# A change to a kernel

A Trainium2 kernel in raw Bass. Each change is traced through the code before it is run; then its result is given, and at the end why.

## The inputs

From the reference program:

~~~python
D_MODEL = 1024
BATCH = 1
SEQ = 512
DEPTH = 1
GRID_W = 64
CTX_LEN = 256
EPS = 1e-6
N_MOD = 6
SSD_EXPAND = 2
D_SSD = SSD_EXPAND * D_MODEL
SSD_HEADDIM = 64
SSD_HEADS = D_SSD // SSD_HEADDIM
SSD_GROUPS = 4
SSD_HPG = SSD_HEADS // SSD_GROUPS
SSD_STATE = 128
SSD_CONV = 3
SSD_CHUNK = 128
D_BC = SSD_GROUPS * SSD_STATE
D_XBC = D_SSD + 2 * D_BC
DT_MIN = 1e-3
DT_MAX = 1e-1
ATT_HEADS = 16
ATT_KV_HEADS = 4
ATT_GROUP = ATT_HEADS // ATT_KV_HEADS
ATT_HEADDIM = 64
WINDOW = 128
ATT_BLOCK = 128
D_Q = ATT_HEADS * ATT_HEADDIM
D_KV = ATT_KV_HEADS * ATT_HEADDIM
ROPE_BASE = 10000.0
D_FF = 2816
FFN_CONV = 3
N_BRANCH = 2
Z0 = 0
XBC0 = Z0 + D_SSD
DT0 = XBC0 + D_XBC
Q0 = DT0 + 2 * SSD_HEADS
K0 = Q0 + D_Q
V0 = K0 + D_KV
G0 = V0 + D_KV
D_IN = G0 + N_BRANCH * D_MODEL
DEPTH_2 = 4
N_MIXERS = 3
N_SGU_LAYERS = (DEPTH_2 + 2) // 3
N_RWKV_LAYERS = (DEPTH_2 + 1) // 3
N_MLA_LAYERS = DEPTH_2 // 3
RMS_EPS = 1e-6
SGU_WIDTH = 2 * D_MODEL
SGU_CHUNK = 128
SGU_GROUPS = 8
MLA_ROPE = 64
def setup_inputs(seed=0):
    out = dict(first_inputs(seed))
    for name, value in second_inputs(seed + 1).items():
        if name != "x":
            out[name + "_2"] = value
    return out
def setup_inputs(seed=0):
    import zlib
    import numpy as np
    out = dict(_drawn_inputs(seed))
    spreads = {}
    factors = {'ctx': 3.501,
     'b_mod': 4.769,
     'norm1_g': 3.985,
     'norm2_g': 3.273,
     'ssd_conv_b': 8.0,
     'ssd_d': 26.944,
     'ssd_norm_g': 6.044,
     'att_sink': 8.0,
     'ffn_conv_b': 8.0,
     'ctx_2': 4.617,
     'c_ctx_2': 2.815,
     'sgu_gain_2': 8.0,
     'sgu_b_s_2': 8.0,
     'rwkv_w_lora1_2': 4.47,
     'rwkv_w_lora2_2': 4.64,
     'rwkv_a0_2': 8.0,
     'rwkv_k_k_2': 8.0,
     'rwkv_k_a_2': 8.0,
     'rwkv_ln_gain_2': 8.0,
     'rwkv_ln_bias_2': 8.0,
     'mla_q_norm_2': 8.0,
     'mla_kv_norm_2': 8.0,
     'mla_w_uq_2': 3.778,
     'mla_qk_gain_q_2': 8.0,
     'mla_qk_gain_k_2': 8.0}
    for name, (base, spread) in spreads.items():
        noise = np.random.default_rng([zlib.crc32(name.encode()), seed]).standard_normal(out[name].shape)
        drawn = base * np.exp(spread * noise) if base else spread * noise
        out[name] = __import__('jax').numpy.asarray(drawn.astype(out[name].dtype))
    for name, factor in factors.items():
        out[name] = (out[name] * factor).astype(out[name].dtype)
    return out
~~~

## The kernel

This version passes the check below. Parts that the changes do not touch are left out, as marked.

~~~python
from contextlib import ExitStack
import concourse.bass as bass
import numpy as np
from concourse import mybir
from concourse.alu_op_type import AluOpType as ALU
F32 = mybir.dt.float32
ACT = mybir.ActivationFunctionType
AX = mybir.AxisListType
P = 128
D = 1024
KD = D // P
TL, TC = 512, 256
T = TL + TC
NT = T // P
EPS = 1e-6
D_SSD, SSD_HEADS, SSD_P, GROUPS, STATE = 2048, 32, 64, 4, 128
D_BC = GROUPS * STATE
D_XBC = D_SSD + 2 * D_BC
KX, KS = D_XBC // P, D_SSD // P
# ... lines 20 to 30 left out
KG = SGU_W // P
RH, RW = 16, 64
CH = 64
BLK = 32
NBLK = 2 * T // CH
NC = T // CH
# ... lines 37 to 40 left out
GRID_W, ROPE_BASE = 64, 10000.0
# ... lines 42 to 66 left out
A_XL = A_SMALL + 512
A_XC = A_XL + KD * TL
# ... lines 69 to 72 left out
A_END = 53200
# ... lines 74 to 79 left out
def rope_tables():
    t = np.arange(TL)
    row, col = (t // GRID_W).astype(np.float32), (t % GRID_W).astype(np.float32)
# ... lines 83 to 116 left out
def prepare(inp):
    g = {n: np.asarray(v) for n, v in inp.items()}
    rows = lambda v: np.broadcast_to(v.reshape(1, -1), (P, v.size))
    half = lambda v: np.concatenate([v, v]).reshape(P, 1)
    w_in = g["w_in"][0]
    vec = {
# ... lines 123 to 187 left out
    both = lambda w: tiles(np.concatenate([w[0], w[1]], 1))
# ... lines 189 to 200 left out
    both = lambda w: np.concatenate([w[0::2], w[1::2]], 3).reshape(MH // 2, P, -1)
# ... lines 202 to 209 left out
class Chip:
    def __init__(self, nc, dram, ctx):
        self.nc, self.dram, self.ctx = nc, dram, ctx
        self.sbuf = ctx.enter_context(nc.sbuf_tensor("sbuf", [P, A_END], F32))
        self.psum = ctx.enter_context(nc.psum_tensor("psum", [P, 8, 512], F32))
        self.stage_done, self.loads_issued = self.lasting("stage_done"), self.lasting("loads_issued")
        self.slot_landed = [self.lasting(f"slot_landed{u}") for u in range(2)]
        self.slot_used = [self.lasting(f"slot_used{u}") for u in range(2)]
        self.n_tiles = 0
        self.n_stages, self.n_sems = 0, [0, 0]
        self.joining = False
# ... lines 221 to 228 left out
    def sem(self, name):
        turn = self.n_stages % 2
# ... lines 231 to 246 left out
    def bank(self, b, n=512, at=0):
        return self.psum[:, b, at:at + n]
    def vec(self, name, col=0, n=None):
        off, w = VOFF[name]
        return self.sbuf[:, A_VEC + off + col:A_VEC + off + col + (w - col if n is None else n)]
# ... lines 252 to 266 left out
class Weights:
    def __init__(self, chip, name, n, words):
        self.chip, self.dram, self.n, self.words = chip, chip.dram[name], n, words
        self.first = chip.n_tiles
        chip.n_tiles += n
# ... lines 272 to 275 left out
    def load(self, sp):
# ... lines 277 to 286 left out
    def used(self, u):
# ... lines 288 to 302 left out
    def __init__(self, chip):
        self.chip, self.nc = chip, chip.nc
        self.index = chip.begin_stage()
# ... lines 306 to 315 left out
class Joined:
    def __init__(self, chip, make):
        self.index = chip.begin_stage()
        chip.joining = True
        self.parts = make()
        chip.joining = False
    def sync(self, sp):
        for part in self.parts:
            part.sync(sp)
    def tensor(self, pe):
        for part in self.parts:
            part.tensor(pe)
    def scalar(self, act):
        for part in self.parts:
            part.scalar(act)
    def vector(self, dve):
        for part in self.parts:
            part.vector(dve)
    def gpsimd(self, pool):
        for part in self.parts:
            part.gpsimd(pool)
class Inputs(Stage):
    def __init__(self, chip):
        super().__init__(chip)
        self.here = chip.sem("inputs_here")
    def sync(self, sp):
        c, d = self.chip, self.chip.dram
        for at, name in ((A_VEC, "vec"), (A_CONST, "const"), (A_XL, "x_in"), (A_XC, "ctx1_in")):
# ... lines 344 to 354 left out
class LoadContext(Stage):
    def __init__(self, chip):
        super().__init__(chip)
        self.here = chip.lasting("context_here")
    def sync(self, sp):
        sp.wait_ge(self.chip.stage_done, 4 * self.index)
        sp.dma_start(self.chip.view(A_XC, KD * TC), self.chip.dram["ctx2_in"]).then_inc(self.here, 16)
class NewContext(Stage):
    def __init__(self, chip, load):
        super().__init__(chip)
        self.here = load.here
# ... lines 366 to 373 left out
class Modulation(Stage):
    def __init__(self, chip, weights, n, conds, bias, out_at):
        super().__init__(chip)
        self.w = Weights(chip, weights, n, 4 * D)
        self.n, self.conds, self.bias = n, conds, bias
        self.out = chip.view(out_at, 4 * n, 2)
        self.cond = chip.view(A_SMALL, KD, 2)
        self.rows = chip.view(A_WORK, n, 512)[0:2]
        self.cond_ready, self.copied, self.turned = (chip.sem(weights + s) for s in ("_cond", "_copied", "_turned"))
    def sync(self, sp):
        self.w.load(sp)
    def scalar(self, act):
        a = self.nc.scalar
        for n, name in enumerate(self.conds):
            a.activation(self.cond[:, :, n], self.chip.vec(name), ACT.Silu).then_inc(self.cond_ready, 1)
        act.sem_inc(self.copied, 2)
        def body(i, u):
            self.w.summed(act, i, u)
            a.activation(one(self.rows, 2 * i + u), self.chip.bank(u)[0:2], ACT.Copy).then_inc(self.copied, 1)
        pairs(act, self.n, body)
    def tensor(self, pe):
        t = self.nc.tensor
        pe.wait_ge(self.cond_ready, 2)
        def body(i, u):
# ... lines 398 to 400 left out
            products(self.nc, self.chip.bank(u)[0:2], [(self.cond[:, k], w[:, k]) for k in range(KD)]).then_inc(self.w.used(u), 1)
# ... lines 402 to 412 left out
class SideModulation:
# ... lines 414 to 418 left out
    def __init__(self, chip):
        self.chip, self.nc = chip, chip.nc
        self.slot = [chip.view(SIDE + b * D, D) for b in range(self.SLOTS)]
        self.rows = chip.view(SIDE + self.SLOTS * D, 3, D)
        self.banks = chip.psum[:, 6:8].rearrange("p b w -> p (b w)")
        self.sums = chip.view(A_SIDE, self.SLOTS, 2)
        self.out = chip.view(A_MOD1, 2 * KD + self.FIRST + self.LATER, 2)
        self.landed = [chip.lasting(f"side_landed{b}") for b in range(self.SLOTS)]
        self.used = [chip.lasting(f"side_used{b}") for b in range(self.SLOTS)]
        self.rows_in, self.rows_ready = chip.lasting("side_rows_in"), chip.lasting("side_rows_ready")
    def rows_of(self, pool):
        pool.dma_start(self.rows.rearrange("p c k -> p (c k)"), self.chip.dram["cond_rows"]).then_inc(self.rows_in, 16)
    def silu(self, act, host):
        act.wait_ge(self.rows_in, 16 * host + 16)
        self.nc.scalar.activation(self.rows, self.rows, ACT.Silu).then_inc(self.rows_ready, 1)
    def start(self, dve, host):
        if host == 0:
            for s in self.used:
                dve.sem_inc(s, 1)
        dve.wait_ge(self.rows_ready, host + 1)
    def plan(self, host, i, u):
        uses, block = [0] * self.SLOTS, {"first": 0, "later": self.FIRST}
        for steps, turns, kinds in self.HOSTS[:host]:
            for slots, kind in zip(steps, kinds):
                block[kind] += turns * len(slots)
                for b in slots:
                    uses[b] += turns
        steps, _, kinds = self.HOSTS[host]
        turn = steps[0] + steps[1]
        kind = kinds[u]
        before = len(steps[0]) if u == 1 else 0
        earlier = before if kinds[0] == kind else 0
        per_turn = sum(len(s) for s, k in zip(steps, kinds) if k == kind)
        for n, b in enumerate(steps[u]):
            yield b, i * turn.count(b) + (uses[b] + turn[:before + n].count(b)), i * per_turn + (block[kind] + earlier + n), kind
    def load(self, pool, host, i, u):
        for b, uses, block, kind in self.plan(host, i, u):
            src = self.chip.dram["w_side"][bass.ds(block, 1)].rearrange("o p k -> (o p) k")
            pool.wait_ge(self.used[b], uses + 1)
            pool.dma_start(self.slot[b], src).then_inc(self.landed[b], 16)
    def reduce(self, dve, host, i, u, junk=None):
        v = self.nc.vector
        junk = self.banks if junk is None else junk
        for b, uses, block, kind in self.plan(host, i, u):
# ... lines 463 to 465 left out
            for n, c in enumerate(conds):
                last = v.tensor_tensor_reduce(junk, self.slot[b], self.rows[:, c], 1.0, 0.0, ALU.mult, ALU.add,
# ... lines 468 to 470 left out
            last.then_inc(self.used[b], 1)
            dve.drain()
            n = len(conds)
# ... lines 474 to 482 stand in the diff
        self.rows = rows or [[(n, m)] for n, (k, t) in enumerate(self.sizes) for m in range(k)]
        self.order = [pair for row in self.rows for pair in row]
        self.last = [max(at for at, (j, m) in enumerate(self.order) if j == n) for n in range(len(jobs))]
        self.banks = banks or range(len(jobs))
        self.squares, self.rms, self.inv = [], [], []
        at = work
        for n, (k, t) in enumerate(self.sizes):
            if few:
                self.rms.append(chip.view(few["roots"][n], t))
# ... lines 492 to 497 left out
        self.factor = [chip.view(A_SMALL + 128 * turn + 32 * n, k) for n, (k, t) in enumerate(self.sizes)]
        self.busy, self.junk = 8, 7
        self.middle = None
        if host:
            host.norm = self
            self.junk = 6
    def row_done(self, eng, n, m):
        if n == 0:
            eng.wait_ge(self.scaled, m + 1)
    def square(self, row, n, m):
        if self.few:
            k, t = self.sizes[n]
            return self.chip.view(self.few["slots"][row % 2] + (0, self.sizes[0][1])[n], t)
        return self.squares[n][:, m]
    def sums_done(self, eng, n):
        eng.wait_ge(self.summed, 1 + sum(last < self.last[n] for last in self.last))
# ... lines 514 to 519 stand in the diff
            k, t = self.sizes[n]
            pe.wait_ge(self.squared, at + 1)
            first = all(j != n for j, _ in self.order[:at])
            last = self.nc.tensor.matmul(self.chip.bank(self.banks[n], t), self.chip.const("ones"), self.square(r, n, m),
                                         start=first, stop=at == self.last[n])
            if at == self.last[n]:
                last.then_inc(self.summed, 1)
            at += 1
        if self.few and r + 2 < len(self.rows):
            last.then_inc(self.taken, 1)
    def scalar(self, act):
# ... lines 531 to 542 stand in the diff
        for n, (k, t) in enumerate(self.sizes):
            self.sums_done(act, n)
            a.activation(self.rms[n], self.chip.bank(self.banks[n], t), ACT.Sqrt, scale=1.0 / (k * P), bias=EPS).then_inc(self.rooted, 1)
        done = 0
        for n, job, i, cols, _ in self.pieces():
            done += 1
            if job.get("shift") is not None:
                act.wait_ge(self.scaled, done)
                a.activation(job["out"][:, i, cols], job["out"][:, i, cols], ACT.Identity, bias=job["shift"][:, i:i + 1]).then_inc(self.shifted, 1)
    def pieces(self):
        for n, (k, t) in enumerate(self.sizes):
            blocks = self.blocks if n == 0 else 1
            for b in range(blocks):
# ... lines 556 to 564 stand in the diff
    def vector(self, dve):
        v = self.nc.vector
        for job, factor in zip(self.jobs, self.factor):
            if job.get("scale") is None:
                v.tensor_copy(factor, job["gain"])
            elif job.get("gain") is None:
                v.tensor_scalar(factor, job["scale"], 1.0, None, ALU.add)
            else:
                v.scalar_tensor_tensor(factor, job["scale"], 1.0, job["gain"], ALU.add, ALU.mult)
        for n, job, i, cols, first in self.pieces():
            if first:
                dve.wait_ge(self.rooted, n + 1)
                v.reciprocal(self.inv[n][:, cols], self.rms[n][:, cols])
                dve.drain()
            v.scalar_tensor_tensor(job["out"][:, i, cols], job["x"][:, i, cols], self.factor[n][:, i:i + 1], self.inv[n][:, cols],
                                   ALU.mult, ALU.mult).then_inc(self.scaled, 1)
# ... lines 581 to 586 left out
LA = DT + NT * 64
SSDW = LA + NT * 64
# ... lines 589 to 594 left out
class Xbc(Stage):
    def __init__(self, chip, side, norm):
        super().__init__(chip)
        self.side, self.norm = side, norm
        norm.busy = 3
        self.w_dt = Weights(chip, "w_dt", 1, KD * 64)
        self.w = Weights(chip, "w_xbc", KX, D)
        self.dt, self.la = chip.view(DT, NT * 64), chip.view(LA, NT * 64)
        at = A_W + D
        self.dt_raw = chip.view(at, T)
        self.dt_y, self.dt_s, self.dt_s2, self.dt_q = (chip.view(at + T + n * NT * 64, NT * 64) for n in range(4))
        self.dt_decay = chip.view(at + T + 4 * NT * 64, 64)
        assert D + T + 4 * NT * 64 + 64 <= WSLOT
        self.dt_raw_out, self.dt_turned, self.dt_biased, self.dt_exp, self.dt_decay_out = (
            chip.sem("dt_" + n) for n in "raw_out turned biased exp decay".split())
        self.h_lat, self.h_ctx = chip.view(A_HL, KD, TL), chip.view(A_HC, KD, TC)
        self.xbc = chip.view(XBC, KX, T)
        self.raw = [chip.view(SSDW + u * PAD, PAD) for u in range(2)]
        self.acc = [chip.view(SSDW + (2 + u) * PAD, PAD) for u in range(2)]
        self.padded, self.copied, self.convolved, self.activated = (
            chip.sem("xbc_" + s) for s in ("padded", "copied", "convolved", "activated"))
# ... lines 616 to 620 left out
    def dt_products(self, pe):
        self.w_dt.landed(pe, 0, 0)
        w = self.w_dt.view(0, KD, 64)
        for part, (at, h, n) in enumerate(((0, self.h_lat, TL), (TL, self.h_ctx, TC))):
# ... lines 625 to 629 left out
        last.then_inc(self.w_dt.used(0), 1)
# ... lines 631 to 670 left out
    def tensor(self, pe):
        self.dt_products(pe)
        for i in range(0, KX // 2):
            for u in range(2):
# ... lines 675 to 680 left out
                products(self.nc, self.chip.bank(2 * u + 1, TC), [(w[:, k], self.h_ctx[:, k]) for k in range(KD)]
                         ).then_inc(self.w.used(u), 1)
# ... lines 683 to 685 left out
    def scalar(self, act):
# ... lines 687 to 689 left out
        a.activation(self.dt_decay, self.chip.vec("a_log"), ACT.Exp).then_inc(self.dt_decay_out, 1)
# ... lines 691 to 737 left out
    def __init__(self, chip):
        super().__init__(chip)
        self.xbc, self.dt, self.la = chip.view(XBC, KX, T), chip.view(DT, NT, 64), chip.view(LA, NT, 64)
        self.chunk = chip.view(SPARE[1], 20, P)
        self.xw = chip.view(SPARE[0], 4, 512)
        self.b_tok = chip.view(SPARE[0] + D_SSD, 4, P)
        self.state = [chip.view(SSDW + d * D_SSD, 4, 512) for d in range(2)]
        self.weight = chip.view(A_SMALL, 32)
        self.decay = chip.view(A_SMALL + 32, 64)
        (self.met, self.staged, self.x_staged, self.turned, self.decayed, self.weighted, self.evac, self.b_out,
         self.shrunk, self.summed, self.updated, self.stored) = (
            chip.sem("states_" + n) for n in (
                "met staged x_staged turned decayed weighted evac b_out shrunk summed updated stored").split())
# ... lines 751 to 824 left out
class SsdOutput(Stage):
    def __init__(self, chip):
        super().__init__(chip)
        self.xbc, self.dt, self.la = chip.view(XBC, KX, T), chip.view(DT, NT, 64), chip.view(LA, NT, 64)
        self.chunk = chip.view(SPARE[1], KX, P)
        self.x_dt = [chip.view(SPARE[0] + D_SSD, D_SSD), chip.view(SSDW, D_SSD)]
        self.cb = [chip.view(SPARE[1] + KX * P + 512 * d, 4, P) for d in range(2)]
        self.state = [chip.view(SSDW + (1 + d) * D_SSD, D_SSD) for d in range(2)]
        at = SSDW + 3 * D_SSD
        self.c_dec = [chip.view(at + 512 * b, 4, P) for b in range(4)]
        self.m = [chip.view(SPARE[0] + 512 * b, 4, P) for b in range(4)]
        self.la_here = chip.view(A_SMALL, 64)
        self.dt_here = chip.view(A_SMALL + 64, 64)
        self.cum = chip.view(A_SMALL + 128, 64)
        (self.met, self.staged, self.x_staged, self.states_in, self.turned, self.scaled, self.bc, self.masked,
         self.cum_sum, self.cum_out, self.spread, self.grown, self.cut, self.exped, self.decayed_m,
         self.decayed_c, self.multiplied, self.evac) = (
            chip.sem("ssd_" + n) for n in (
                "met staged x_staged states_in turned scaled bc masked cum_sum cum_out spread grown cut exped "
                "decayed_m decayed_c multiplied evac").split())
        self.zero = chip.view(A_SMALL + 192, P)
# ... lines 846 to 883 left out
    def tensor(self, pe):
        t = self.nc.tensor
        c = self.chip
        for i in range(0, 4):
# ... lines 888 to 913 left out
            pe.wait_ge(self.scaled, 8 * i + 8)
# ... lines 915 to 931 left out
    def vector(self, dve):
# ... lines 933 to 935 left out
        for i in range(0, 4):
# ... lines 937 to 939 left out
            for g in range(GROUPS):
                dve.wait_ge(self.turned, 4 * i + g + 1)
                for d in range(2):
                    v.tensor_tensor(self.x_dt[d][:, 512 * g:512 * g + 512].rearrange("p (h e) -> p h e", e=SSD_P),
                                    c.bank(g).rearrange("p (h e) -> p h e", e=SSD_P),
                                    over(self.dt_here[:, 32 * d + 8 * g:32 * d + 8 * g + 8], SSD_P), ALU.mult
                                    ).then_inc(self.scaled, 1)
# ... lines 947 to 951 left out
            def out(q):
                dve.wait_ge(self.multiplied, 16 * i + 2 * q + 2)
                for m in range(2):
                    tile = 2 * q + m
                    last = v.scalar_tensor_tensor(self.xbc[:, tile, bass.ds(i * P + 2 * P, P)], self.chunk[:, tile],
                                                  c.vec("ssd_d", tile, 1), self.y_bank(q, m), ALU.mult, ALU.add)
# ... lines 958 to 979 left out
class GateZ(Stage):
    def __init__(self, chip, side):
        super().__init__(chip)
        self.side = side
        self.w = Weights(chip, "w_z", KS, D)
        self.h = chip.view(A_HL, KD, TL)
# ... lines 986 to 991 stand in the diff
        self.side.rows_of(pool)
        pairs(pool, KS, lambda i, u: self.side.load(pool, 1, i, u))
    def tensor(self, pe):
        for i in range(0, KS // 2):
            for u in range(2):
                self.w.landed(pe, i, u)
# ... lines 998 to 1003 stand in the diff
        for i in range(0, KS // 2):
            for u in range(2):
# ... lines 1006 to 1011 stand in the diff
        for i in range(0, KS // 2):
            for u in range(2):
                dve.wait_ge(self.activated, 2 * i + u + 3)
                y = one(self.y, 2 * i + u)[:, TC:T]
                self.nc.vector.tensor_tensor(y, y, self.z[u], ALU.mult).then_inc(self.used, 1)
# ... lines 1017 to 1025 stand in the diff
        at = ATT + KD * TL
        self.tables = chip.view(at, 2 * TL + P)
        self.cos, self.sin = chip.view(at, TL), chip.view(at + TL, TL)
        self.swap = chip.view(at + 2 * TL, P)
# ... lines 1030 to 1034 left out
        assert KD * 384 + 3 * TL <= WSLOT and KV * DH == TC
        self.raw = [chip.view(A_W + self.w.slot(1) * WSLOT + KD * 384 + n * TL, TL) for n in range(3)]
        self.v = chip.view(XBC, KX, T)[:, 0:NT, 0:TC]
        self.q = [chip.view(at + n * TL, TL) for n in range(2)]
        at += 2 * TL
        self.s = [chip.view(at + b * 4 * 640, 4, 640) for b in range(2)]
# ... lines 1041 to 1047 stand in the diff
         self.values, self.values_out, self.scored, self.masked, self.peaked, self.exped, self.normed, self.turned, self.pt_out,
         self.summed, self.out, self.ctx_out) = (
            chip.sem("att_" + n) for n in (
# ... lines 1051 to 1060 left out
    def sync(self, sp):
        self.w.load(sp)
    def tensor(self, pe):
        t, c = self.nc.tensor, self.chip
        def project(g, n, bank):
            if n == 0:
                self.w.landed(pe, g // 2, g % 2)
            w = self.w.view(g % 2, KD, 384)
            first = (256, 0, P, 256)[n]
            out, h = (c.bank(bank), self.h_lat) if n < 3 else (c.bank(bank, TC), self.h_ctx)
            products(self.nc, out, [(w[:, k, first:first + P], h[:, k]) for k in range(KD)]).then_inc(self.projected, 1)
# ... lines 1072 to 1078 left out
        def scores(g, n, m):
# ... lines 1080 to 1085 left out
                pe.wait_ge(self.ctx_out, 16 * g + 4 * n + 2 * m)
            q = [self.q[m][64 * e:64 * e + 64, P * n:P * n + P] for e in range(2)]
            k = [self.k[64 * e:64 * e + 64] for e in range(2)]
            for e in range(2):
# ... lines 1090 to 1096 stand in the diff
        for m in range(NT):
            h, at = (self.h_ctx, m * P) if m < 2 else (self.h_lat, (m - 2) * P)
            last = products(self.nc, c.bank(4 + m // 2, KV * DH, KV * DH * (m % 2)),
                            [(h[:, k, at:at + P], self.wv[:, k]) for k in range(KD)])
# ... lines 1101 to 1103 left out
        for g in range(KV):
            for m in range(2):
                scores(g, 0, m)
            if g + 1 == KV:
                pe.drain().then_inc(self.w.used(g % 2), 1)
            for n in range(4):
# ... lines 1110 to 1113 left out
                if g + 1 < KV:
                    if n > 0:
                        pe.wait_ge(self.copied, 3 * g + n + 3)
                    project(g + 1, n, 7)
                    if n == 3 and g + 2 < KV:
                        pe.drain().then_inc(self.w.used((g + 1) % 2), 1)
# ... lines 1120 to 1139 left out
                                        start=(j == 0), stop=(j == len(self.key_tiles(n)) - 1))
                last.then_inc(self.summed, 1)
    def scalar(self, act):
        a, c = self.nc.scalar, self.chip
        act.dma_start(self.tables, c.dram["rope_att"]).then_inc(self.tables_in, 16)
        act.dma_start(self.mask, c.dram["win_mask"]).then_inc(self.tables_in, 16)
        act.dma_start(self.wv.rearrange("p k m -> p (k m)"), c.dram["w_att_v"]).then_inc(self.wv_in, 16)
        def copies(g, n, bank):
            act.wait_ge(self.projected, 4 * g + n + 1)
            if n < 3:
                a.activation(self.raw[n], c.bank(bank), ACT.Copy).then_inc(self.copied, 1)
            else:
# ... lines 1152 to 1243 left out
class Merge(Stage):
    def __init__(self, chip, side):
        super().__init__(chip)
        self.side, self.junk = side, chip.view(A_HC, D)
        self.w = Weights(chip, "w_merge", KD, 40 * P)
        self.h = chip.view(A_HL, KD, TL)
        self.y_ssd, self.y_att = chip.view(XBC, KX, T), chip.view(Y_ATT, KD, TL)
        at = ATT + KD * TL
        self.out = chip.view(at, KD, TL)
        at += KD * TL
        self.gates = [[chip.view(at + (2 * u + n) * TL, TL) for n in range(2)] for u in range(2)]
        self.gated, self.merged = chip.sem("merge_gated"), chip.sem("merge_merged")
        self.gate_sums = chip.sem("merge_gate_sums")
# ... lines 1257 to 1261 left out
    def tensor(self, pe):
        for i in range(0, KD // 2):
            for u in range(2):
# ... lines 1265 to 1271 left out
                products(self.nc, bank[3], [(w[:, 32 + k], self.y_att[:, k]) for k in range(KD)]).then_inc(self.w.used(u), 1)
    def scalar(self, act):
        self.side.silu(act, 2)
        for i in range(0, KD // 2):
            for u in range(2):
# ... lines 1277 to 1280 left out
                last.then_inc(self.gated, 1)
# ... lines 1282 to 1294 left out
class Residual(Stage):
    def __init__(self, chip, name, kt, y, gate, y_ctx=None, gate_ctx=None):
        super().__init__(chip)
        self.w = Weights(chip, name, KD, kt * P)
        self.kt = kt
        self.parts = [(chip.view(A_XL, KD, TL), y, gate, TL)]
        if y_ctx is not None:
            self.parts.append((chip.view(A_XC, KD, TC), y_ctx, gate_ctx, TC))
        self.added = chip.sem(name + "_added")
        self.norm = None
    def row_done(self, eng, n, m):
        eng.wait_ge(self.added, m + 3)
# ... lines 1307 to 1329 left out
class StrassenResidual(Stage):
# ... lines 1331 to 1352 left out
        at = 0
        for i, (x, gate, n) in enumerate(parts):
# ... lines 1355 to 1365 left out
        self.norm = None
    ROWS = (4, 0, 5, 1, 6, 2, 7, 3)
    def row_done(self, eng, n, m):
        eng.wait_ge(self.added, 7 * (m % (KD // 2)) + (7 if m < KD // 2 else 6))
# ... lines 1370 to 1421 left out
        for minus, gate in self.negated:
# ... lines 1423 to 1430 left out
class FfnUp(Stage):
# ... lines 1432 to 1434 left out
    def __init__(self, chip, norm):
        super().__init__(chip)
        self.norm = norm
        norm.middle = self.first_sums
        self.w = Weights(chip, "w_up", KF, 2 * D)
        self.h = chip.view(A_HL, KD, TL)
        self.g = chip.view(FFN_G, KF, TL)
        at = FFN_G + KF * TL
        self.raw = [[chip.view(at + (2 * u + n) * FPAD, FPAD) for n in range(2)] for u in range(2)]
        at += 4 * FPAD
        self.acc = [[chip.view(at + (2 * u + n) * TL, TL) for n in range(2)] for u in range(2)]
        at += 4 * TL
        self.b_sums = {n: chip.view(at + i * self.HALF * self.WIDTH, self.HALF, self.WIDTH) for i, n in enumerate(StrassenResidual.B_SUMS)}
        at += 5 * self.HALF * self.WIDTH
        self.a_sums = {n: chip.view(at + i * self.HALF * P, self.HALF, P) for i, n in enumerate(StrassenResidual.A_SUMS)}
        assert at + 5 * self.HALF * P <= A_END
        self.padded, self.a_ready, self.b_ready, self.products_done, self.first, self.added, self.convolved, self.activated, self.gated = (
            chip.sem("ffn_" + s) for s in "padded a_ready b_ready products first added convolved activated gated".split())
# ... lines 1453 to 1460 left out
    def tensor(self, pe):
        S = StrassenResidual
        for j in range(KF):
# ... lines 1464 to 1485 left out
            pe.drain().then_inc(self.w.used(j % 2), 1)
    def scalar(self, act):
        a, S = self.nc.scalar, StrassenResidual
        def silu(j):
            act.wait_ge(self.convolved, j + 1)
            a.activation(self.acc[j % 2][0], self.acc[j % 2][0], ACT.Silu, bias=self.chip.vec("ffn_b", j, 1)
                         ).then_inc(self.activated, 1)
# ... lines 1493 to 1513 left out
    def vector(self, dve):
        v, S = self.nc.vector, StrassenResidual
# ... lines 1516 to 1526 left out
        def gate(j):
            dve.wait_ge(self.activated, j + 1)
            v.scalar_tensor_tensor(self.g[:, j], self.acc[j % 2][1], self.chip.vec("ffn_b", j + KF, 1), self.acc[j % 2][0],
                                   ALU.add, ALU.mult).then_inc(self.gated, 1)
# ... lines 1531 to 1538 left out
        for j in range(KF):
            for i, n in enumerate(self.PRODUCTS):
# ... lines 1541 to 1553 left out
                if n == 3 and j >= 1:
                    gate(j - 1)
# ... lines 1556 to 1558 left out
        gate(KF - 1)
class Store(Stage):
    def __init__(self, chip):
        super().__init__(chip)
        self.stored = chip.sem("stored")
# ... lines 1564 to 1567 left out
def block1(chip, side):
# ... lines 1569 to 1572 left out
    g1, g2 = chip.vec("norm1_g"), chip.vec("norm2_g")
    job_lat = dict(x=x_lat, out=h_lat, gain=g1, scale=part(1, 0), shift=part(0, 0))
    job_ctx = dict(x=x_ctx, out=h_ctx, gain=g1, scale=part(1, 1), shift=part(0, 1))
    y = chip.view(XBC, KX, T)[:, 0:KS, TC:T]
    merged = chip.view(ATT + KD * TL, KD, TL)
    g = chip.view(FFN_G, KF, TL)
    def ffn():
        out1 = StrassenResidual(chip, "w_out1", merged, [(x_lat, part(2, 0), TL)], A_WORK, A_HL)
        norm = Norm(chip, "norm_ffn", [dict(x=x_lat, out=h_lat, gain=g2, scale=part(4, 0), shift=part(3, 0))], A_WORK + KD // 2 * 5 * TL // 2,
                    rows=[[(0, m)] for m in out1.ROWS], host=out1, by_host=6, banks=[7], turn=1)
        return [out1, norm, FfnUp(chip, norm)]
# ... lines 1584 to 1600 stand in the diff
                    rows=[[(0, m)] for m in range(KD)], host=residual, by_host=KD - 1, banks=[7], turn=2)
        return [residual, norm, NewContext(chip, load)]
    return stages, down
SGU_V = A_WORK
class SguValues(Stage):
    def __init__(self, chip, layer, nt, norm):
        super().__init__(chip)
        self.nt, self.norm = nt, norm
        self.w = Weights(chip, f"w_sgu_v{layer}", 4, 4 * D)
        self.h_lat, self.h_ctx = chip.view(A_HL, KD, TL), chip.view(A_HC, KD, TC)
        self.v = chip.view(SGU_V, KG, nt, P)
        self.junk = chip.view(SGU_V + KG * T, 4, P)
        self.sums = chip.view(A_SMALL, 4, nt)
        self.activated, self.summed = chip.sem(f"sgu{layer}_v"), chip.sem(f"sgu{layer}_v_summed")
    def sync(self, sp):
        self.w.load(sp)
    def tensor(self, pe):
        def body(i, u):
            self.w.landed(pe, i, u)
            w = self.w.view(u, KD, 512)
            for t in range(self.nt):
                h, at = (self.h_lat, t * P) if t < 4 else (self.h_ctx, (t - 4) * P)
                x = u * self.nt + t
                pe.wait_ge(self.activated, 2 * self.nt * i + x + 1)
# ... lines 1625 to 1632 left out
            last.then_inc(self.w.used(u), 1)
        pairs(pe, 4, body)
    def scalar(self, act):
        act.sem_inc(self.activated, 4)
        def body(i, u):
            for t in range(self.nt):
# ... lines 1639 to 1643 left out
                self.nc.scalar.activation(self.v[:, bass.ds(8 * i + 4 * u, 4), t], self.chip.bank(x % 4).rearrange("p (m f) -> p m f", f=P),
                                          ACT.Gelu_apprx_tanh).then_inc(self.activated, 1)
        pairs(act, 4, body)
    def vector(self, dve):
        def body(i, u):
            for t in range(self.nt):
                v = self.v[:, bass.ds(8 * i + 4 * u, 4), t]
                dve.drain()
                dve.wait_ge(self.activated, 2 * self.nt * i + u * self.nt + t + 5)
# ... lines 1653 to 1656 left out
class SguMix(Stage):
    def __init__(self, chip, layer, j, nt, side):
        super().__init__(chip)
        self.nt, self.j, self.layer, self.side = nt, j, layer, side
# ... lines 1661 to 1665 left out
        at = SGU_V + KG * T
# ... lines 1667 to 1675 left out
        (self.bs_in, self.totalled, self.rooted, self.inverted, self.staged, self.mixed, self.u_done,
         self.activated, self.gated) = (
            chip.sem(f"sgu{layer}_{n}") for n in "bs_in totalled rooted inverted staged mixed u_done activated gated".split())
    def banks(self, u):
# ... lines 1680 to 1682 left out
    def gpsimd(self, pool):
# ... lines 1684 to 1686 left out
        def stage(i, u):
            pool.wait_ge(self.gated, 2 * i + u + 1)
            self.nc.gpsimd.tensor_tensor(self.staged_v[u], one(self.v, 2 * i + u), over(self.inv, P), ALU.mult
                                         ).then_inc(self.staged, 1)
        def load(i, u):
# ... lines 1692 to 1702 left out
    def tensor(self, pe):
        def body(i, u):
# ... lines 1705 to 1708 left out
            pe.wait_ge(self.gated, j + 1)
# ... lines 1710 to 1714 left out
            if self.nt > 4:
                pe.wait_ge(self.gated, j + 2)
# ... lines 1717 to 1720 left out
            pe.drain().then_inc(self.w.used(u), 1)
        pairs(pe, KG, body)
    def scalar(self, act):
# ... lines 1724 to 1726 left out
        a.activation(self.total, self.total, ACT.Sqrt, scale=1.0 / SGU_W, bias=EPS).then_inc(self.rooted, 1)
        if self.side:
            self.side.silu(act, 3)
        def body(i, u):
            mix, ub, zb = self.banks(u)
            self.w.summed(act, i, u)
            act.wait_ge(self.gated, 2 * i + u + 1)
# ... lines 1734 to 1737 left out
            last.then_inc(self.activated, 1)
# ... lines 1739 to 1765 left out
class SguMixSeven(Stage):
# ... lines 1767 to 1775 left out
        at = SGU_V + KG * T
# ... lines 1777 to 1793 left out
        self.gated = chip.sem(f"sgu{layer}_gated")
# ... lines 1795 to 1809 left out
        S = StrassenResidual
# ... lines 1811 to 1841 left out
        a, S = self.nc.scalar, StrassenResidual
# ... lines 1843 to 1860 left out
    def vector(self, dve):
        v, S = self.nc.vector, StrassenResidual
# ... lines 1863 to 1874 left out
        def gate(j):
# ... lines 1876 to 1920 left out
def sgu_layer(chip, layer, j, nt, before, side=None):
    s = chip.view(SGU_V, KG, nt * P)
    gate = modulated(chip, layer, 2)
    parts = [(chip.view(A_XL, KD, TL), gate[0], TL), (chip.view(A_XC, KD, TC), gate[1], TC)]
    def values():
        stages = before()
        if nt == 6:
            norm = norm2(chip, layer, FFN_G + KF * TL + (KD + 2) * TL, rows=[[(1, m)] for m in range(KD)] + [[(0, m)] for m in range(KD)],
                         host=stages[1], banks=[7, 0], blocks=4)
# ... lines 1930 to 1934 left out
class Project(Stage):
    def __init__(self, chip, name, n, parts, out, norm=None, previous=None, rank=None, row=0):
        super().__init__(chip)
        self.norm, self.previous, self.rank, self.row = norm, previous, rank, row
        self.w = Weights(chip, name, n, D)
        self.n, self.parts, self.out = n, parts, out
        self.copied = chip.sem(name + "_copied")
# ... lines 1942 to 1960 left out
    def scalar(self, act):
        def body(i, u):
            self.w.summed(act, i, u)
            out = one(self.out, 2 * i + u) if self.n > 1 else self.out[:, 0]
            banks = [self.chip.bank(2 * u + n, t) for n, (x, t, at) in enumerate(self.parts)]
# ... lines 1966 to 1978 left out
class Mla(Stage):
# ... lines 1980 to 1986 left out
        at = MLAW
# ... lines 1988 to 2021 left out
    def rows(self, h):
# ... lines 2023 to 2033 left out
    def tensor(self, pe):
# ... lines 2035 to 2084 left out
        def turn(h, n):
# ... lines 2086 to 2267 left out
    def __init__(self, chip):
        super().__init__(chip)
        self.w = Weights(chip, "w_mla_z", MH, D)
        self.h = chip.view(A_HL, KD, TL)
        self.y = chip.view(O_MLA, MH, TL)
        self.z = [chip.view(MLAW + u * TL, TL) for u in range(2)]
        self.activated, self.used = chip.sem("mla_z_activated"), chip.sem("mla_z_used")
# ... lines 2275 to 2297 left out
def mla_layer(chip, layer, before):
    h_lat, h_ctx = chip.view(A_HL, KD, TL), chip.view(A_HC, KD, TC)
    both = [(h_lat, TL, 0), (h_ctx, TC, TL)]
# ... lines 2301 to 2303 left out
    def projected():
        stages = before()
        norm = norm2(chip, layer, A_WORK + 18432, rows=both_rows(stages[0]), host=stages[0], by_host=6, banks=[7, 0])
        rank = Norm(chip, "norm_rank", [dict(x=cq, out=cq, gain=chip.vec("q_norm")), dict(x=ckv[:, :, 0:TL], out=ckv[:, :, 0:TL], gain=kvn),
                                        dict(x=ckv[:, :, TL:T], out=ckv[:, :, TL:T], gain=kvn)], MLAW,
                    rows=[[(0, m)] for m in range(6)] + [[(1, m), (2, m)] for m in range(2)], by_host=7, banks=[4, 5, 6], turn=2)
# ... lines 2310 to 2329 left out
        self.norm = norm
        names = {4: "w_rwkv_lw", 5: "w_rwkv_la", 0: "w_rwkv_r", 1: "w_rwkv_k", 2: "w_rwkv_v", 3: "w_rwkv_z"}
        self.w = {c: Weights(chip, names[c], 1, D) if c > 3 else Weights(chip, names[c], self.PAIRS, 2 * D) for c in self.ORDER}
        self.parts = [(chip.view(A_HC, KD, TC), 0, TC), (chip.view(A_HL, KD, TL), TC, TL)]
        at = RWKV
# ... lines 2335 to 2339 left out
        at = A_W + 2 * D
        self.a_sums = {n: chip.view(at + i * self.HALF * P, self.HALF, P) for i, n in enumerate(StrassenResidual.A_SUMS)}
        at = A_W + WSLOT + 2 * D
# ... lines 2343 to 2345 left out
        self.mixed, self.multiplied, self.copied, self.a_ready, self.b_ready, self.summed, self.first, self.added, self.gated, self.out_free = (
            chip.sem("rwkv_" + s) for s in "mixed multiplied copied a_ready b_ready summed first added gated out_free".split())
# ... lines 2348 to 2365 left out
        v, S = self.nc.vector, StrassenResidual
# ... lines 2367 to 2383 left out
        for h, at, n in reversed(self.parts):
# ... lines 2385 to 2390 left out
        for h, at, n in self.parts:
# ... lines 2392 to 2427 left out
        S = StrassenResidual
# ... lines 2429 to 2470 left out
        a, S = self.nc.scalar, StrassenResidual
# ... lines 2472 to 2512 left out
class RwkvTerms(Stage):
    def __init__(self, chip):
# ... lines 2515 to 2517 left out
        at = RWKV
        self.starts, self.strict, at = chip.view(at, T), chip.view(at + T, BLK), at + T + BLK
# ... lines 2520 to 2527 left out
        row = lambda n: chip.view(at + n * T, T)
        self.sg, self.a = [row(0), row(1)], [row(2), row(3)]
        self.kk_raw, self.norm, self.kk = row(4), row(5), row(6)
# ... lines 2531 to 2534 left out
        at = A_HL + TERMS * T
# ... lines 2536 to 2539 left out
        at = A_W + self.w.slot(0) * WSLOT + self.w.words
        self.blocks, at = chip.view(at, NBLK, BLK), at + NBLK * BLK
        self.inverse, self.inverse_t, at = *(chip.view(at + i * BLK * BLK, BLK * BLK)[0:4 * NBLK] for i in range(2)), at + 2 * BLK * BLK
# ... lines 2543 to 2546 left out
        at = DECAYS + KD * 2 * NC + KD
# ... lines 2548 to 2576 left out
    def sync(self, sp):
# ... lines 2578 to 2581 left out
        def load(m, u):
# ... lines 2583 to 2614 left out
    def store_blocks(self, sp, m):
        blocks = self.chip.dram["blocks"][m].rearrange("(q k) (i c) -> q i k c", q=4, c=BLK)
# ... lines 2617 to 2641 left out
    def tensor(self, pe):
# ... lines 2643 to 2680 left out
        def blocks(m, u):
            pe.wait_ge(self.done, m + 2)
            pe.sem_inc(self.pe_waited, 1)
            for d, (row, col) in enumerate(((0, 2), (2, 0))):
                o = self.out[u][d]
                for c in range(NC):
                    for r in range(2):
                        for h in range(2):
                            hs, rows, cols = slice(CH * h, CH * h + CH), CH * h + BLK * r, BLK * (NC * d + c)
# ... lines 2690 to 2745 left out
    def vector(self, dve):
# ... lines 2747 to 2797 left out
        def blocks(m, u, i):
# ... lines 2799 to 2817 left out
class RwkvScan(Stage):
    def __init__(self, chip, before):
        super().__init__(chip)
        self.before = before
        self.masks_at = before.masks_at
        at = RWKV + T + BLK + 8 * T
# ... lines 2824 to 2841 left out
        row = lambda: chip.view(at, T)
        self.bonus, at = row(), at + T
        self.gate, at = row(), at + T
        self.squares, at = row(), at + T
        self.inv, at = row(), at + T
# ... lines 2847 to 2852 left out
        (self.zeroed, self.blank, self.landed, self.ready, self.taken, self.inverse_ready, self.inverse_stored) = (
            chip.sem("scan_" + n) for n in "zeroed blank landed ready taken inverse_ready inverse_stored".split())
        self.masks_in = before.masks_in
        (self.mean_sum, self.centred, self.squared, self.var_sum, self.rooted, self.scaled) = (
            chip.sem("scan_" + n) for n in "mean_sum centred squared var_sum rooted scaled".split())
# ... lines 2858 to 2881 left out
    def slots(self, d, b, n):
# ... lines 2883 to 2887 left out
    def rows(self, h, half):
# ... lines 2889 to 2891 left out
    def row(self, m):
# ... lines 2893 to 2904 left out
    def sync(self, sp):
# ... lines 2906 to 2936 left out
        def blocks(m):
# ... lines 2938 to 2990 left out
    def tensor(self, pe):
        t = self.nc.tensor
        wait = pe.wait_ge
# ... lines 2994 to 3004 left out
        at = lambda x: lambda s: x[:, s]
        id64 = lambda s: ident
        def make(n, m, pos, past):
# ... lines 3008 to 3041 left out
            for s in range(BATCH):
                for h in range(2):
                    for d in range(2):
                        rows = self.rows(h, d)
# ... lines 3046 to 3053 left out
            for s in range(BATCH):
                for h in range(2):
                    for d in range(2):
                        rows = self.rows(h, 1 - d)
# ... lines 3058 to 3111 left out
    def scalar(self, act):
        a = self.nc.scalar
        copy = lambda to, of: a.activation(to, of, ACT.Copy)
        def make(n, m, pos, past):
# ... lines 3116 to 3127 left out
            for d in range(2):
                act.wait_ge(self.tt_sums[d], n + 1)
                for h in range(2):
                    rows = self.rows(h, d)
# ... lines 3132 to 3143 left out
        def roots(m):
# ... lines 3145 to 3162 left out
        after, before = ("lo", "up"), ("up", "lo")
# ... lines 3164 to 3249 left out
def rwkv_layer(chip, layer, before):
    y = chip.view(Y_RWKV, KD, T)
    gate = modulated(chip, layer, 2)
    def features():
        stages = before()
        spare = [A_W + u * WSLOT + 2 * KG * P for u in range(2)]
        norm = norm2(chip, layer, None, rows=both_rows(stages[0]), host=stages[0], by_host=6, banks=[7, 0],
                     few=dict(slots=spare, roots=[SGU_V + KG * T + 5 * KG // 2 * T // 2, spare[0] + T]))
# ... lines 3258 to 3265 left out
        chip = Chip(nc, dram, ctx)
        stages = (stages_of or all_stages)(chip)
        assert [stage.index for stage in stages] == list(range(len(stages)))
        block = ctx.enter_context(nc.Block())
        def walk(eng, run, between=lambda n: None):
# ... lines 3271 to 3301 left out
    side = SideModulation(chip)
# ... lines 3303 to 3310 left out
def kernel(**inputs):
# ... lines 3312 to 3315 left out
    dram = {n: nc.dram_tensor(n, a.shape, F32, kind="ExternalInput").ap() for n, a in arrays.items()}
    for n, shape in SCRATCH.items():
        dram[n] = nc.dram_tensor(n, shape, F32, kind="Internal").ap()
    dram["out"] = nc.dram_tensor("out", (P, KD * TL), F32, kind="ExternalOutput").ap()
# ... lines 3320 to 3322 left out
~~~

## The check

Each version is built for the chip and then run in the instruction-level simulator with its race detector on. The run must end, and the outputs must be finite and agree with the reference within bounds. A version can fail by a data race, a semaphore race, a deadlock, NaN or inf, wrong values, a read of memory that it has not written, or a refusal by the build. The simulator fills memory that was never written with NaN and refuses most reads of bytes that still belong to an earlier tile.

## Change 1, to the kernel above

~~~diff
--- before.py
+++ after.py
@@ -474,9 +474,10 @@
             v.tensor_tensor(one(self.out, block + 2 * KD)[:, 0:n], self.sums[:, b, 0:n],
                             self.chip.vec_at("b_mod", block + 2 * KD).broadcast_to([P, n]), ALU.add)
 class Norm(Stage):
-    def __init__(self, chip, name, jobs, work, rows=None, host=None, by_host=0, banks=None, few=None, blocks=1, turn=0):
+    def __init__(self, chip, name, jobs, work, rows=None, host=None, by_host=0, banks=None, few=None, blocks=1, turn=0, started=0, placed=False):
         super().__init__(chip)
         self.jobs, self.host, self.by_host, self.few, self.blocks = jobs, host, by_host, few, blocks
+        self.started, self.placed = started, placed
         self.squared, self.summed, self.rooted, self.scaled, self.shifted, self.taken = (
             chip.sem(f"{name}_{s}") for s in ("squared", "summed", "rooted", "scaled", "shifted", "taken"))
         self.sizes = [job["x"].shape[1:] for job in jobs]
@@ -514,6 +515,12 @@
     def square_row(self, act, r, sources):
         for (n, m), x in zip(self.rows[r], sources):
             self.nc.scalar.activation(self.square(r, n, m), x, ACT.Square).then_inc(self.squared, 1)
+    def next_row(self, act, r):
+        for n, m in self.rows[r]:
+            self.host.row_done(act, n, m)
+        if self.few and r >= 2:
+            act.wait_ge(self.taken, r - 1)
+        self.square_row(act, r, [self.jobs[n]["x"][:, m] for n, m in self.rows[r]])
     def sum_row(self, pe, r):
         at = sum(len(row) for row in self.rows[:r])
         for n, m in self.rows[r]:
@@ -531,12 +538,8 @@
         a = self.nc.scalar
         if self.host:
             a.activation(self.chip.view(A_SMALL + 500, 1), self.chip.const("ones")[:, 0:1], ACT.Sqrt)
-            for r, row in enumerate(self.rows):
-                for n, m in row:
-                    self.host.row_done(act, n, m)
-                if self.few and r >= 2:
-                    act.wait_ge(self.taken, r - 1)
-                self.square_row(act, r, [self.jobs[n]["x"][:, m] for n, m in row])
+            for r in range(self.started, len(self.rows)):
+                self.next_row(act, r)
         elif self.by_host == 0:
             for r, row in enumerate(self.rows):
                 self.square_row(act, r, [self.jobs[n]["x"][:, m] for n, m in row])
@@ -556,9 +559,12 @@
                 for i in range(k):
                     yield n, self.jobs[n], i, slice(t // blocks * b, t // blocks * (b + 1)), i == 0
     def tensor(self, pe):
+        if not self.placed:
+            self.last_sums(pe)
+            self.keep_busy()
+    def last_sums(self, pe):
         for r in range(self.by_host, len(self.rows)):
             self.sum_row(pe, r)
-        self.keep_busy()
     def keep_busy(self):
         for i in range(self.busy):
             self.nc.tensor.matmul(self.chip.bank(self.junk), self.chip.const("ones"), self.chip.view(A_CONST, 512), start=True, stop=True)
@@ -986,6 +992,9 @@
         self.y = chip.view(XBC, KX, T)
         self.z = [chip.view(SSDW + u * TL, TL) for u in range(2)]
         self.activated, self.used = chip.sem("z_activated"), chip.sem("z_used")
+        self.norm = None
+    def row_done(self, eng, n, m):
+        eng.wait_ge(self.used, m + 3)
     def sync(self, sp):
         self.w.load(sp)
     def gpsimd(self, pool):
@@ -998,6 +1007,8 @@
                 pe.wait_ge(self.activated, 2 * i + u + 1)
                 w = self.w.view(u, KD, P)
                 products(self.nc, self.chip.bank(u), [(w[:, k], self.h[:, k]) for k in range(KD)]).then_inc(self.w.used(u), 1)
+                if 2 * i + u >= 2:
+                    self.norm.sum_row(pe, 2 * i + u - 2)
     def scalar(self, act):
         self.side.silu(act, 1)
         act.sem_inc(self.activated, 2)
@@ -1006,6 +1017,8 @@
                 self.w.summed(act, i, u)
                 act.wait_ge(self.used, 2 * i + u + 1)
                 self.nc.scalar.activation(self.z[u], self.chip.bank(u), ACT.Silu).then_inc(self.activated, 1)
+                if 2 * i + u >= 1:
+                    self.norm.next_row(act, 2 * i + u - 1)
     def vector(self, dve):
         dve.sem_inc(self.used, 2)
         self.side.start(dve, 1)
@@ -1017,9 +1030,11 @@
                 self.side.reduce(dve, 1, i, u)
 ATT = A_WORK + KS * T
 Y_ATT = ATT
+ATT_END = ATT + KD * TL + 2 * TL + 4 * P + T + 2 * TL + 2 * 4 * 640 + 5 * 512
 class Attention(Stage):
-    def __init__(self, chip):
+    def __init__(self, chip, gate, norm):
         super().__init__(chip)
+        self.gate, self.norm = gate, norm
         self.w = Weights(chip, "w_qkv", KV, KD * 384)
         self.h_lat, self.h_ctx = chip.view(A_HL, KD, TL), chip.view(A_HC, KD, TC)
         self.y = chip.view(Y_ATT, KD, TL)
@@ -1041,7 +1056,7 @@
         self.wv = chip.view(at + 4 * 640, KD, KV * DH)
         at += 2 * 4 * 640
         self.pt = chip.view(at, 5, 512)
-        assert at + 5 * 512 <= A_END
+        assert at + 5 * 512 == ATT_END and ATT_END + TL <= A_END
         small = A_SMALL
         self.mx, self.neg, self.den, self.es, self.inv = (chip.view(small + 4 * n, 4) for n in range(5))
         (self.tables_in, self.wv_in, self.projected, self.copied, self.swapped, self.cosined, self.rotated, self.context_in,
@@ -1090,7 +1105,11 @@
                 t.matmul(c.bank(2 * e, width), q[e], k[e][:, TC + a:TC + a + width], start=True, stop=True)
             for e in range(2):
                 t.matmul(c.bank(2 * e + 1, TC), q[e], k[e][:, 0:TC], start=True, stop=True).then_inc(self.scored, 1)
-        for n in range(4):
+        pe.wait_ge(self.gate.activated, KS + 1)
+        project(0, 0, 0)
+        self.norm.last_sums(pe)
+        pe.wait_ge(self.gate.activated, KS + 2)
+        for n in range(1, 4):
             project(0, n, n)
         pe.drain().then_inc(self.w.used(0), 1)
         pe.wait_ge(self.wv_in, 16)
@@ -1584,17 +1603,21 @@
     def inputs():
         norm = Norm(chip, "norm_in", [job_lat, job_ctx], A_WORK)
         return [norm, Xbc(chip, side, norm)]
+    def attention():
+        gate, load = GateZ(chip, side), LoadContext(chip)
+        norm = Norm(chip, "norm_ssd", [dict(x=y, out=y, gain=chip.vec("ssd_g"))], None, host=gate, by_host=KS - 2, started=KS - 1, banks=[7],
+                    few=dict(slots=[ATT, ATT + TL], roots=[ATT_END]), turn=2, placed=True)
+        return [gate, load, norm, Attention(chip, gate, norm)]
     stages = [
         Inputs(chip),
         Modulation(chip, "w_mod1", 4, ("c", "c_ctx"), "b_mod", A_MOD1),
         Joined(chip, inputs),
         SsdStates(chip), SsdOutput(chip),
-        GateZ(chip, side),
-        (load := LoadContext(chip)),
-        Norm(chip, "norm_ssd", [dict(x=y, out=y, gain=chip.vec("ssd_g"))], SSDW),
-        Attention(chip), Merge(chip, side),
+        (gated := Joined(chip, attention)),
+        Merge(chip, side),
         Joined(chip, ffn),
     ]
+    load = gated.parts[1]
     def down():
         residual = Residual(chip, "w_down", KF, lambda k: g[:, k], part(5, 0))
         norm = Norm(chip, "norm_out", [dict(x=x_lat, out=x_lat, gain=chip.vec("final_g"))], FFN_G + KF * TL,
~~~

### Trace

1. The diff, hunk by hunk.
 - Norm gains `started` and `placed`, stored only.
 - `next_row` takes over the host loop: it waits on `host.row_done` and `taken`, then writes one row of squares.
 - Norm.scalar runs `next_row` from `started` on.
 - Norm.tensor does nothing if `placed`; `last_sums` sums the rows from `by_host`.
 - GateZ gets `norm` and `row_done` (wait on `used`, m + 3), `sum_row` on PE and `next_row` on ScalarE.
 - Attention takes `gate` and `norm`. Its first projection comes ahead of the last sums, behind waits on `gate.activated`. `ATT_END` names the end of its space.
 - The stage list joins GateZ, LoadContext, Norm (`banks=[7]`, slots ATT and ATT+TL, root at ATT_END) and Attention; `load` becomes `gated.parts[1]`.

2. GateZ's row arithmetic. KS = 16. The vector engine adds 2 to `used` at the start, then 1 per product, so row m is finished at m + 3. `row_done(m)` waits for m + 3. ScalarE at tile j = 2i+u writes z[u] and for j >= 1 calls `next_row(j-1)`. Tile 1 calls row 0 (used >= 3), tile 8 calls row 7 (used >= 10), tile 15 calls row 14 (used >= 17). Row 15 comes from Norm.scalar with `started=KS-1`, used >= 18; the total is 2 + 16 = 18. Every row is squared once, after its product.

3. PE's row arithmetic. PE at tile j >= 2 calls `sum_row(j-2)`, giving rows 0 to 13. `by_host=KS-2` leaves rows 14 and 15 for `last_sums`. `sum_row(r)` waits for squared >= r + 1, which ScalarE raises in row order. `start` is true only for row 0 and `stop` only for row 15. The group is complete.

4. Can the engines wait in a circle? PE tile 2 needs activated >= 3 (the initial 2 plus ScalarE tile 0). Then `sum_row(0)` needs square 0, which ScalarE makes at tile 1, after the vector product of tile 0. That product needs ScalarE tile 0 only. ScalarE tile 2 needs PE tile 2's matmuls, issued before `sum_row(0)`. For `taken`: `next_row(2)` at ScalarE tile 3 waits for taken >= 1, from PE's `sum_row(0)` at tile 2. `next_row(14)` at tile 15 waits for taken >= 13, from `sum_row(12)` at PE tile 14. `sum_row` increments while r + 2 < 16, so r = 0 to 13 yields 14, and `next_row(15)` wants 14. No cycle appears there.

5. The head of Attention on PE. `project(0, 0, 0)` writes bank 0 after gate.activated >= 17, meaning ScalarE tile 14 has read bank 0. Banks 1 to 3 wait for 18, meaning tile 15 has read bank 1. `last_sums` sits between, needing squares 14 and 15, which need ScalarE tile 15 and the vector products, none of which needs PE again. The moved projection is ordered against the bank reads it replaces.

6. Which banks does GateZ already use? PE and ScalarE use banks 0 and 1 through `bank(u)`. The norm's sums now occupy bank 7: `self.chip.bank(self.banks[n], t)` with t = 512 is the entire bank, from `sum_row(0)` at tile 2 until the Sqrt in Norm.scalar. Does anything else touch bank 7 in that span? GateZ.vector ends each tile with `self.side.reduce(dve, 1, i, u)`, without a `junk` argument. In `reduce`, `junk = self.banks if junk is None else junk`, and `self.banks = chip.psum[:, 6:8]`, that is banks 6 and 7, 1024 words. Each `v.tensor_tensor_reduce(junk, self.slot[b], ...)` has this as its output. So the vector engine overwrites all of bank 7 during GateZ.

7. Is any order set between those writes and the sums? Take row 0. The vector engine finishes product 0 (used = 3), then starts reduce(1, 0, 0), waiting only for side data. ScalarE squares row 0 on used >= 3, and PE's `sum_row(0)` waits only for squared >= 1 and writes bank 7. Nothing PE waits on comes from reduce(1, 0, 0); `last.then_inc(self.used[b], 1)` is the side's own semaphore, awaited by Pool. For a middle row, 7: product 7 sets used = 10, and reduce(1, 3, 1) follows unordered with PE's later `sum_row(7)`. In the other direction the reduce waits on nothing PE raises after a sum, so later reduces also land between accumulating matmuls. The HOSTS table is not printed, so the blocks per step are unseen, but host 1 loads and reduces in this loop and `plan` yields from its steps. An empty host 1 would make its loads pointless.

8. What does that do on the chip? The Trainium skill's PSUM page says a TensorE write and a VectorE write to one bank and quadrant at once raise PSUM_COLLISION, and that VectorE writes do not alter the written-bits. Even without a collision in time, a later matmul would add onto the junk product left there, so the sum of squares would also be wrong. Distinct addresses in the same bank and quadrant would not help against the collision, and here the addresses coincide.

9. SBUF. With XBC presumed at A_WORK, wv, the root and the scores lie in the tail of the work area. The side's slots and rows start at SIDE, whose value is left out. After used = 18 ScalarE may go on to the root write and `act.dma_start(self.wv...)` while the last reduce still reads its slot and rows; only the PE sums stand between, not the vector engine. This could be a second race, but it rests on an unseen address. The root itself has the assert `ATT_END + TL <= A_END`; A_WORK is unseen, so the total cannot be formed.

10. LoadContext now waits for 4 * index of the joined stage. It writes A_XC, which neither GateZ nor Attention reads in printed lines; NewContext uses `load.here`. The reference `gated.parts[1]` is the LoadContext in the returned list, and `load` is bound before `down` can run.

11. Weighing. The row counts, slot reuse and the handover of banks 0 to 3 at Attention's head close. The failure is bank 7, claimed for the norm's running sum while the unchanged side reduction in the same stage uses banks 6 and 7 as its output. No semaphore joins the two, so the race detector should meet it early in GateZ, ahead of any comparison of values. The forecast is a data race in PSUM.

Verdict before the run: it fails with a data race (chance of passing: 3 in 100).

### Result

The version failed with a data race.

~~~text
PsumBankConflict: PSUM bank conflict (core 0): PE WRITE(psum) and the earlier DVE WRITE(psum) both use PSUM bank 7, partitions 0-31, and nothing orders them: the earlier instruction is DVE instruction #720 and engine PE is only synchronized with DVE instructions through #719.
Prior Instruction I-25100 : DVE TENSOR_TENSOR_REDUCE wait:S[side_landed0]>=208 out=[dt.float32@psum_set+3072:[[4096, 128], [1, 1024]], dt.float32@sbuf_set+1980:[[53200, 128], [1, 1]]] in=[dt.float32@sbuf_set+48080:[[53200, 128], [1, 1024]], dt.float32@sbuf_set+50128:[[53200, 128], [1, 1024]], 0, 1] isa_opcode=174 verify=True op_name=TENSOR_TENSOR_REDUCE rd1_en=True subdim=0 shape=CustomDveShape.TTSS imm2=0.0 row=1 perf_max=0 stateful=False 
Current Instruction I-3374 :  PE Matmult wait:S[norm_ssd_squared]>=1 out=[dt.float32@psum_set+3584:[[4096, 128], [1, 512]]] in=[dt.float32@sbuf_set+37314:[[53200, 128], [1, 512]], dt.float32@sbuf_set+924:[[53200, 128], [1, 128]]] start_tensor_calc=True stop_tensor_calc=False tile_size=(128, 128) tile_position=(0, 0)  update:S[norm_ssd_taken]++1
~~~

## Trying a fix

Steps 6 and 7 found it. DVE #720, I-25100, is the side's TENSOR_TENSOR_REDUCE over banks 6 and 7; PE's Matmult I-3374 is `sum_row(0)`, ordered only through #719. Step 9's overlap is confirmed: slot at 48080 lies in `wv`, rows from 50128 reach the root.

~~~diff
--- before.py
+++ after.py
@@ -995,5 +995,5 @@
         self.norm = None
     def row_done(self, eng, n, m):
-        eng.wait_ge(self.used, m + 3)
+        eng.wait_ge(self.used, m + 3 if m + 1 < KS else KS + 3)
     def sync(self, sp):
         self.w.load(sp)
@@ -1028,5 +1028,6 @@
                 y = one(self.y, 2 * i + u)[:, TC:T]
                 self.nc.vector.tensor_tensor(y, y, self.z[u], ALU.mult).then_inc(self.used, 1)
-                self.side.reduce(dve, 1, i, u)
+                self.side.reduce(dve, 1, i, u, self.chip.view(ATT + 2 * TL, D))
+        dve.drain().then_inc(self.used, 1)
 ATT = A_WORK + KS * T
 Y_ATT = ATT
~~~

The junk moves to 1024 words past the two square slots, likely dead until Attention writes `y`, so bank 7 holds only the sum. The drain makes `used` 19; row 15 waits for it, placing the root, the `wv` load and PE's later banks after the last reduction. Up to that drain DVE needs nothing from row 15, so no circle forms. Left-out Attention lines or another unordered overlap across the joined stages remain the main risk. Chance of passing: 77 in 100.

The patched version passed the check.

The run confirms that the patched version passes the check; it was not run on a chip. The patch cures the fault: GateZ's reductions leave bank 7, and the root, `wv` and PE's later banks come after the last one. It gives up the overlap of the last reduction with row 15's square and sum. That this second order is needed rests on addresses, since no run tested that edit alone; "likely dead" was a guess at left-out lines.

## Why change 1 failed

The deciding rule is the one in the check's message: writes by two engines to one PSUM bank on the same partitions need an order between them. The PSUM page of the Trainium skill says what a chip does otherwise: accesses by two engines to one bank and quadrant that overlap in time, reads included, raise `PSUM_COLLISION`. Even without overlap in time, junk enters the running sum.

In the passing kernel `norm_ssd` was a separate stage after GateZ, on default bank 0, so the side's reductions had ended before its sums began.

The trace in hindsight. The forecast was right, by the true cause; step 6 decided it, with step 7's missing order.

Step 7 has one false phrase: "the reduce waits on nothing PE raises after a sum". Tile j's reduction follows a wait for `activated` >= j + 3, which needs PE's tile j products, issued after `sum_row(j-3)`. Later sums stay exposed, so the finding holds.

Step 9 rested on unseen addresses. The message puts the square's slot ATT at 37314, so `ATT_END` is 52418, the root ends at 52930 and `wv` covers 47298 to 49345. The side's slot 0 covers 48080 to 49103, inside `wv`, and its three rows run from 50128 to 53199, across the root. The second race through `wv` is likely, but no run showed it. Whether the last reduction reads the third row, where the root lies, hangs on left-out lines. HOSTS stayed unseen; the message confirms a side reduction.

To carry over. When an accumulation is moved into a stage that runs other work, list every PSUM bank that the stage's engines read or write, default scratch outputs such as `junk` included. Where another engine uses the accumulation's bank and quadrant, find what orders that access against the matmuls, and see that no foreign write falls inside the running sum.
